# A change to a kernel

A Trainium2 kernel in Tile for eight cores. Each change is traced through the code before it is run; then its result is given, and at the end why.

## The inputs

From the reference program:

~~~python
D_MODEL = 1024
BATCH = 1
SEQ = 1024
DEPTH = 1
GRID_W = 64
CTX_LEN = 256
EPS = 1e-6
N_MOD = 6
F_GROUPS = 8
F_GROUP_DIM = 128
F_WIDTH = F_GROUPS * F_GROUP_DIM
SSD_HEADS = 32
SSD_HEAD_DIM = 64
SSD_INNER = SSD_HEADS * SSD_HEAD_DIM
SSD_GROUPS = 4
SSD_HPG = SSD_HEADS // SSD_GROUPS
SSD_STATE = 128
SSD_BC = SSD_GROUPS * SSD_STATE
SSD_CONV = 3
SSD_CHUNK = 128
XBC_WIDTH = SSD_INNER + 2 * SSD_BC
D_FF = 2816
FFN_CONV = 3
IN_WIDTHS = (F_WIDTH, XBC_WIDTH, SSD_INNER, 2 * SSD_HEADS, D_MODEL, D_MODEL)
IN_TOTAL = F_WIDTH + XBC_WIDTH + SSD_INNER + 2 * SSD_HEADS + 2 * D_MODEL
kernel_name = "hybrid_fnet_ssd_convffn_dit_block"
_first_inputs = setup_float32
_narrow_inputs = setup_float32
~~~

The reference program's inputs, by name, type and shape, before any split over the cores:

~~~text
x: bfloat16 [1, 1024, 1024]
c: bfloat16 [1, 1024]
ctx: bfloat16 [1, 256, 1024]
c_ctx: bfloat16 [1024]
w_mod: bfloat16 [1, 1024, 6144]
b_mod: bfloat16 [1, 6144]
norm1_g: bfloat16 [1, 1024]
w_in: bfloat16 [1, 1024, 8256]
conv_ssd_w: bfloat16 [1, 3, 3072]
conv_ssd_b: bfloat16 [1, 3072]
dt_bias: bfloat16 [1, 2, 32]
a_log: bfloat16 [1, 2, 32]
d_skip: bfloat16 [1, 32]
ssd_norm_g: bfloat16 [1, 2048]
w_fa: bfloat16 [1, 1024, 1024]
w_sb: bfloat16 [1, 2048, 1024]
w_o: bfloat16 [1, 1024, 1024]
norm2_g: bfloat16 [1, 1024]
w_up: bfloat16 [1, 1024, 5632]
conv_ffn_w: bfloat16 [1, 3, 3, 5632]
conv_ffn_b: bfloat16 [1, 5632]
w_down: bfloat16 [1, 2816, 1024]
final_g: bfloat16 [1024]
~~~

## The kernel

This version passes the check below. Parts that the changes do not touch are left out, as marked.

~~~python
import contextlib
import numpy as np
import ml_dtypes
import concourse.bass as bass
from concourse import mybir
BF = mybir.dt.bfloat16
F32 = mybir.dt.float32
AF = mybir.ActivationFunctionType
OP = mybir.AluOpType
CH8 = ("core_a", "core_b", "hbm")
GROUPS = [list(range(8))]
EPS = 1e-6
SYNC = mybir.DependencyInfo(mybir.DependencyClass.Sync, mybir.DependencyReason.DATA)
def input_shard_spec():
    return {"d_skip": (None, CH8)}
def _constants():
    i = np.arange(128)
    eye = np.eye(128)
    le = (i[:, None] <= i[None, :]).astype(np.float64)
    ge = (i[:, None] >= i[None, :]).astype(np.float64)
    gt = (i[:, None] > i[None, :]).astype(np.float64)
    lt = (i[:, None] < i[None, :]).astype(np.float64)
    ones = np.ones((128, 128))
# ... lines 24 to 34 left out
OFF_X, OFF_B, OFF_C, OFF_Z, OFF_DT, OFF_G = 1024, 3072, 3584, 4096, 6144, 6208
FT = [(0, 128), (128, 128), (256, 96)]
def kernel(tc, ins, outs):
    nc = tc.nc
    V, A, G, T, SP = nc.vector, nc.scalar, nc.gpsimd, nc.tensor, nc.sync
# ... lines 40 to 44 left out
    pid = nc.partition_id()
    grp = (pid // 2) * 128
    w_in = ins["w_in"][0].rearrange("(t p) c -> p t c", p=128)
    w_up = ins["w_up"][0].rearrange("(t p) c -> p t c", p=128)
    w_mod = ins["w_mod"][0].rearrange("(t p) c -> p t c", p=128)
    with contextlib.ExitStack() as es:
        wp = es.enter_context(tc.tile_pool(name="wp", bufs=1))
        sb = es.enter_context(tc.tile_pool(name="sb", bufs=1))
        ps = es.enter_context(tc.psum_pool(name="ps", bufs=1))
        es1 = es.enter_context(contextlib.ExitStack())
        p1 = es1.enter_context(tc.tile_pool(name="p1", bufs=1))
        def psum(tag="mm", bufs=5, shape=(128, 512), dt=F32):
            return ps.tile(list(shape), dt, tag=tag, bufs=bufs, name=tag)
        def tpsum():
            return psum(shape=(128, 1024), dt=BF)
        def after(inst, prev):
            tc.add_manual_dep(inst.ins, prev.ins.name, SYNC, reason="issue order")
        def gather(dst, src, stream):
            with tc.collective(replica_groups=GROUPS, shared_outs=[dst], sems=1, stream=stream) as cc:
                (recv,) = cc.sems
                inc = cc.remote_dma_broadcast_einops(dst, src, remote_sem=recv, repeat="R p f -> S p R f")
                cc.wait_inc(recv, inc, acquire=[dst])
        def alltoall(dst, src, stream):
            with tc.collective(replica_groups=GROUPS, shared_outs=[dst], sems=1, stream=stream) as cc:
                (recv,) = cc.sems
                inc = cc.remote_dma_broadcast_einops(dst, src, remote_sem=recv, rearrange="R P S F -> S P R F")
                cc.wait_inc(recv, inc, acquire=[dst])
        ne = [0]
        def evict(dst, src):
            ne[0] += 1
            if ne[0] % 2:
                V.tensor_copy(dst, src)
            else:
                A.copy(dst, src)
        def row128(ap):
            return ap.rearrange("(a b) -> a b", b=128)
        rows = sb.tile([26, 128], BF, name="rows")
        rows2 = sb.tile([14, 128], BF, name="rows2")
        wm = wp.tile([128, 8, 768], BF, name="wm", tag="S1")
        wmA, wmB = wm[:, :, 0:256], wm[:, :, 256:768]
        xown = p1.tile([128, 1024], BF, name="xown", tag="fT")
        cown = p1.tile([32, 1024], BF, name="cown", tag="osb")
        eye_t = sb.tile([128, 128], BF, name="eye_t")
        eye = eye_t[:]
        SP.dma_start(out=wmA, in_=w_mod[:, :, bass.ds(pid * 256, 256)])
        A.dma_start(out=rows[0:8, :], in_=row128(ins["c"][0]))
        A.dma_start(out=rows[8:16, :], in_=row128(ins["c_ctx"][:]))
        A.dma_start(out=rows[16:24, :], in_=row128(ins["norm1_g"][0]))
        SP.dma_start(out=rows[24:26, :], in_=row128(ins["b_mod"][0, bass.ds(pid * 256, 256)]))
        SP.dma_start(out=eye_t[:], in_=eye_d[:])
        SP.dma_start(out=xown[:], in_=ins["x"][0, bass.ds(pid * 128, 128), :])
        SP.dma_start(out=cown[:], in_=ins["ctx"][0, bass.ds(pid * 32, 32), :])
        w1 = wp.tile([128, 8, 896], BF, name="w1", tag="S2")
        wdt = wp.tile([128, 8, 2, 4], BF, name="wdt")
        SP.dma_start(out=w1[:, :, 256:384], in_=w_in[:, :, bass.ds(grp + OFF_B, 128)])
        first_w = SP.dma_start(out=w1[:, :, 0:256], in_=w_in[:, :, bass.ds(pid * 256 + OFF_X, 256)])
        cst = sb.tile([128, 7, 128], BF, name="cst")
        le, ge, gt, lt, ones = (cst[:, j, :] for j in range(5))
        dtb = sb.tile([128, 2, 4], BF, name="dtb")
        alog = sb.tile([128, 2, 4], BF, name="alog")
        dsk = sb.tile([128, 2], BF, name="dsk")
        later = []
# ... lines 107 to 109 left out
        SP.dma_start(out=w1[:, :, 384:512], in_=w_in[:, :, bass.ds(grp + OFF_C, 128)])
        SP.dma_start(out=cst[:].rearrange("p a b -> p (a b)"), in_=cst_d[:])
        crow = sb.tile([4, 512], BF, name="crow")
        cw, cb = ins["conv_ssd_w"][0], ins["conv_ssd_b"]
        for lo, n, off in ((0, 256, pid * 256), (256, 128, grp + 2048), (384, 128, grp + 2560)):
            SP.dma_start(out=crow[0:3, lo:lo + n], in_=cw[:, bass.ds(off, n)])
            SP.dma_start(out=crow[3:4, lo:lo + n], in_=cb[:, bass.ds(off, n)])
        with nc.allow_non_contiguous_dma(reason="small parameters"):
            for d in range(2):
                SP.dma_start(out=dtb[:, d, :], in_=ins["dt_bias"][0, d, bass.ds(pid * 4, 4)].partition_broadcast(128))
                SP.dma_start(out=alog[:, d, :], in_=ins["a_log"][0, d, bass.ds(pid * 4, 4)].partition_broadcast(128))
        later.append(SP.dma_start(out=w1[:, :, 640:896], in_=w_in[:, :, bass.ds(pid * 256 + OFF_Z, 256)]))
        later.append(SP.dma_start(out=w1[:, :, 512:640], in_=w_in[:, :, bass.ds(pid * 128, 128)]))
        with nc.allow_non_contiguous_dma(reason="small parameters"):
            for h in range(4):
                SP.dma_start(out=dsk[64 * (h % 2):64 * (h % 2) + 64, h // 2:h // 2 + 1], in_=ins["d_skip"][0, h:h + 1].partition_broadcast(64))
        SP.dma_start(out=rows2[0:8, :], in_=row128(ins["norm2_g"][0]))
        SP.dma_start(out=rows2[8:12, :], in_=row128(ins["b_mod"][0, bass.ds(pid * 512 + 2048, 512)]))
        SP.dma_start(out=rows2[12:14, :], in_=row128(ins["ssd_norm_g"][0, bass.ds(pid * 256, 256)]))
        tab = wp.tile([128, 8, 2, 512], BF, name="tab", tag="S5")
        wg = [wp.tile([128, 4, 2048], BF, name="wg%d" % q, tag="S%d" % (6 + q)) for q in range(2)]
        for q in range(4):
            later.append(SP.dma_start(out=tab[:, 2 * q:2 * q + 2, :, :].rearrange("p a b c -> p (a b c)"), in_=tab_d[:, 2048 * q:2048 * q + 2048]))
        later.append(SP.dma_start(out=wmB, in_=w_mod[:, :, bass.ds(pid * 512 + 2048, 512)]))
        for q in range(2):
            for u in range(2):
                later.append(SP.dma_start(out=wg[q][:, 2 * u:2 * u + 2, :], in_=w_in[:, 4 * q + 2 * u:4 * q + 2 * u + 2, OFF_G:OFF_G + 2048]))
        mhalf = sb.tile([128, 4], F32, name="mhalf")
        G.memset(mhalf[:], -0.5)
        ssq = sb.tile([128, 2], F32, name="ssq")
        G.memset(ssq[:], 1.0)
        pt = tpsum()
        T.transpose(pt[:, 0:26], rows[:, :], eye[0:26, 0:26])
        cols = sb.tile([128, 26], F32, name="cols")
        V.tensor_copy(cols[:], pt[:, 0:26])
        sil = sb.tile([128, 8, 2], BF, name="sil")
        A.activation(sil[:].rearrange("p t v -> p v t"), pt[:, 0:16].rearrange("p (v t) -> p v t", v=2), AF.Silu)
        pm = psum()
        for j in range(2):
            for t in range(8):
                T.matmul(pm[:, 2 * j:2 * j + 2], wmA[:, t, 128 * j:128 * j + 128], sil[:, t, :], start=(t == 0), stop=(t == 7))
        modA = sb.tile([128, 2, 2], F32, name="modA")
# ... lines 152 to 154 left out
        modsA = sb.tile([128, 8, 4], F32, name="modsA")
        gather(modsA[:], modA[:].rearrange("p j v -> p (j v)"), "m")
        mA = modsA[:].rearrange("p r (j v) -> p (r j) v", v=2)
        sc1 = sb.tile([128, 8, 2], F32, name="sc1")
# ... lines 159 to 161 left out
        rst = sb.tile([128, 2], F32, name="rst")
        jx = p1.tile([128, 1024], BF, name="jx", tag="AB")
# ... lines 164 to 169 left out
        ho = sb.tile([128, 2, 4, 160], BF, name="ho")
        hall = wp.tile([128, 2, 8, 4, 160], BF, name="hall", tag="S4")
        hev = []
        for g in range(2):
# ... lines 174 to 178 left out
            for u in range(4):
# ... lines 180 to 183 left out
                else:
                    A.activation(ho[:, g, u, 32:160], pt[:, 128 * u:128 * u + 128], AF.Identity, scale=sc1[:, t, 0:1], bias=sh1[:, t, 0:1])
                    hev.append(A.activation(ho[:, g, u, 0:32], pt2[:, 32 * u:32 * u + 32], AF.Identity, scale=sc1[:, t, 1:2], bias=sh1[:, t, 1:2]))
            gather(hall[:, g].rearrange("p r u f -> p r (u f)"), ho[:, g].rearrange("p u f -> p (u f)"), "h%d" % g)
        for ld in later:
            after(ld, hev[-1])
        def hslice(t, blk):
            v = hall[:, t // 4, :, t % 4, :]
            return v[:, :, 0:32] if blk == 0 else v[:, 4 * blk - 4:4 * blk, 32:160]
        pt = tpsum()
        for t in range(4):
            T.transpose(pt[:, 4 * t:4 * t + 4], crow[:, 128 * t:128 * t + 128], eye[0:4, 0:4])
        ccol = sb.tile([128, 4, 4], F32, name="ccol")
        after(V.tensor_copy(ccol[:].rearrange("p a b -> p (a b)"), pt[:, 0:16]), hev[-1])
        man = es.enter_context(contextlib.ExitStack())
        man.enter_context(tc.manual_schedule(engines={mybir.EngineType.PE, mybir.EngineType.Activation, mybir.EngineType.DVE}))
        xb = p1.tile([128, 4, 1284], BF, name="xb", tag="xb")
        for lo, n in ((0, 1), (257, 2), (1283, 1)):
            G.memset(xb[:, :, lo:lo + n], 0.0)
        xc = p1.tile([128, 4, 1282], BF, name="xc")
        LAT = 258
        def ctok(c):
            o = 128 * c if c < 2 else LAT + 128 * (c - 2)
            return slice(o, o + 128)
        def proj_mm(ti, blk, p, ts):
            n = 256 if blk == 0 else 512
            for t in ts:
                T.matmul(p[:, :n], w1[:, t, 128 * ti:128 * ti + 128], hslice(t, blk), start=(t == 0), stop=(t == 7))
        def proj_ev(ti, blk, p):
            n = 256 if blk == 0 else 512
            lo = 1 if blk == 0 else 259 + 512 * (blk - 1)
            A.copy(xb[:, ti, lo:lo + n], p[:, :n])
        cvs = {}
        def conv(ti):
            cv = p1.tile([128, 1282], BF, tag="cv", bufs=2, name="cv")
            V.tensor_scalar(cv[:], xb[:, ti, 0:1282], ccol[:, ti, 0:1], None, OP.mult)
            for k in (1, 2):
                tp = p1.tile([128, 1282], BF, tag="tp", bufs=2, name="tp")
                V.tensor_scalar(tp[:], xb[:, ti, k:1282 + k], ccol[:, ti, k:k + 1], None, OP.mult)
                V.tensor_tensor(cv[:], cv[:], tp[:], OP.add)
            cvs[ti] = cv
        def silu(ti):
            return A.activation(xc[:, ti, :], cvs[ti][:], AF.Silu, bias=ccol[:, ti, 3:4])
        BLK = (1, 2, 0)
        pp = {(ti, blk): psum("d", 1) if (ti, blk) == (0, 0) else psum() for ti in (2, 0) for blk in BLK}
        for ti in (2, 0):
            for blk in BLK:
                proj_mm(ti, blk, pp[ti, blk], range(4))
        hcd = p1.tile([128, 8, 256], BF, name="hcd", tag="AB")
        for g in range(2):
            for u in range(4):
                V.tensor_copy(hcd[:, 4 * g + u, :].rearrange("p (r f) -> p r f", r=8), hall[:, g, :, u, 0:32])
        pdt = psum("y", 2)
        for c in (2, 3, 4, 5, 6, 7, 8, 9, 0, 1):
            for t in range(8):
                l = hcd[:, t, 128 * c:128 * c + 128] if c < 2 else hall[:, t // 4, c - 2, t % 4, 32:160]
                T.matmul(pdt[:, 8 * c:8 * c + 8], l, wdt[:, t, :, :].rearrange("p a b -> p (a b)"), start=(t == 0), stop=(t == 7))
        dt = sb.tile([128, 10, 8], F32, name="dt")
        V.tensor_tensor(dt[:], pdt[:, 0:80].rearrange("p (c j) -> p c j", c=10),
                        dtb[:].rearrange("p a b -> p (a b)").unsqueeze(1).to_broadcast([128, 10, 8]), OP.add)
        ab = sb.tile([128, 10, 8], F32, name="ab")
        V.scalar_tensor_tensor(ab[:], dt[:], -1.0, dt[:], OP.mult, OP.max)
        A.preload_act_table_set("natural_log_exp_and_others")
        ea = sb.tile([128, 8], F32, name="ea")
        A.activation(ea[:], alog[:].rearrange("p a b -> p (a b)"), AF.Exp)
        A.activation(ab[:], ab[:], AF.Exp, scale=-1.0)
        A.activation(ab[:], ab[:], AF.Ln, bias=1.0)
        V.tensor_scalar(dt[:], dt[:], 0.0, None, OP.max)
        V.tensor_tensor(dt[:], dt[:], ab[:], OP.add)
        la = sb.tile([128, 10, 8], BF, name="la")
        V.scalar_tensor_tensor(la[:], dt[:], -1.0, ea[:].unsqueeze(1).to_broadcast([128, 10, 8]), OP.mult, OP.mult)
        for ti in (2, 0):
            for blk in BLK:
                proj_mm(ti, blk, pp[ti, blk], range(4, 8))
                proj_ev(ti, blk, pp[ti, blk])
        pd = psum("y", 2)
        la2 = la[:].rearrange("p c j -> p (c j)")
        for k, m in enumerate((gt, lt, ones, le, ge)):
            T.matmul(pd[:, 80 * k:80 * k + 80], m, la2, start=True, stop=True)
        dec = sb.tile([128, 5, 10, 8], F32, name="dec")
        A.activation(dec[:].rearrange("p a c j -> p (a c j)"), pd[:, 0:400], AF.Exp)
        L = p1.tile([128, 8, 2, 512], BF, name="L")
        def decay_rhs(lc):
            out_ = []
            for d in range(2):
                rhs = p1.tile([128, 4, 128], BF, tag="rhs", bufs=2, name="rhs")
                (V, G)[d].tensor_tensor(rhs[:], cst[:, d, :].unsqueeze(1).to_broadcast([128, 4, 128]),
                                        la[:, lc + 2, 4 * d:4 * d + 4].unsqueeze(2).to_broadcast([128, 4, 128]), OP.mult)
                out_.append(rhs)
            return out_
        def decay_mm(lc, d, rhs):
            pD = psum("d", 1)
            T.matmul(pD[:], (gt, lt)[d], rhs[:].rearrange("p h l -> p (h l)"), start=True, stop=True)
            A.activation(L[:, lc, d, :], pD[:], AF.Exp)
        rh = decay_rhs(0)
        conv(2)
        dd = sb.tile([128, 10, 8], F32, name="dd")
        V.tensor_tensor(dd[:, :, 0:4], dt[:, :, 0:4], dec[:, 0, :, 0:4], OP.mult)
        V.tensor_tensor(dd[:, :, 4:8], dt[:, :, 4:8], dec[:, 1, :, 4:8], OP.mult)
        ey = sb.tile([128, 10, 8], F32, name="ey")
        V.tensor_copy(ey[:, :, 0:4], dec[:, 3, :, 0:4])
        V.tensor_copy(ey[:, :, 4:8], dec[:, 4, :, 4:8])
        conv(0)
        pq = {}
        for k, blk in enumerate(BLK):
            pq[blk] = psum()
            proj_mm(1, blk, pq[blk], range(8))
            if k == 0:
                for d in range(2):
                    decay_mm(0, d, rh[d])
                silu(2)
                silu(0)
            proj_ev(1, blk, pq[blk])
        conv(1)
        for k, blk in enumerate(BLK):
            p = psum()
            proj_mm(3, blk, p, range(8))
            proj_ev(3, blk, p)
            if k == 0:
                silu(1)
        zs = p1.tile([128, 2, 1024], BF, name="zs")
        mxi = sb.tile([128, 8, 128], BF, name="mxi")
        mxo = sb.tile([128, 8, 128], BF, name="mxo")
        cols2 = sb.tile([128, 14], F32, name="cols2")
        modB = sb.tile([128, 4], F32, name="modB")
        modsB = sb.tile([128, 8, 4], F32, name="modsB")
        gsc = sb.tile([128, 2], F32, name="gsc")
        mB = modsB[:].rearrange("p r j -> p (r j)")
        sh2 = mB[:, 8:16]
        sc2 = sb.tile([128, 8], F32, name="sc2")
        mrow = sb.tile([128, 2, 1024], BF, name="mrow")
        gate = sb.tile([128, 2048], BF, name="gate")
        def zproj(b, ti):
            p = psum()
            for t in range(8):
                T.matmul(p[:], w1[:, t, 640 + 128 * ti:768 + 128 * ti], hslice(t, 1 + b), start=(t == 0), stop=(t == 7))
                yield
            th = p1.tile([128, 512], BF, tag="w1k", bufs=4, name="th")
            A.activation(th[:], p[:], AF.Tanh, scale=0.5)
            V.scalar_tensor_tensor(zs[:, ti, 512 * b:512 * b + 512], th[:], 1.0, p[:], OP.add, OP.mult)
        def fourier():
            fT = p1.tile([128, 1024], BF, name="fT", tag="fT")
            for b in range(2):
                p = psum()
                for t in range(8):
                    T.matmul(p[:], w1[:, t, 512:640], hslice(t, 1 + b), start=(t == 0), stop=(t == 7))
                    yield
                A.copy(fT[:, 512 * b:512 * b + 512], p[:])
            AB = p1.tile([128, 2, 4, 256], BF, name="AB", tag="AB")
            for par in range(2):
                for b2 in range(2):
                    p = psum()
                    for q in range(2):
                        b = 2 * b2 + q
                        T.matmul(p[:, 256 * q:256 * q + 256], fT[:].rearrange("p (i w) -> p w i", w=2)[:, par, 128 * b:128 * b + 128],
                                 cst[:, 5:7, :].rearrange("p a f -> p (a f)"), start=True, stop=True)
                    A.copy(AB[:, par, 2 * b2:2 * b2 + 2, :].rearrange("p b f -> p (b f)"), p[:])
                    yield
            eo = []
            osb = p1.tile([128, 512], F32, name="osb", tag="osb")
            for par in (1, 0):
                p = psum()
                n = 0
                for b in range(4):
                    for w in range(2):
                        T.matmul(p[:], AB[:, par, b, 128 * w:128 * w + 128], tab[:, 4 * par + b, w, :], start=(n == 0), stop=(n == 7))
                        n += 1
                        yield
                if par == 1:
                    A.copy(osb[:], p[:])
            V.tensor_tensor(mxi[:, 0:4, :], p[:].rearrange("p (s f) -> p s f", s=4), osb[:].rearrange("p (s f) -> p s f", s=4), OP.add)
            V.tensor_tensor(mxi[:, 4:8, :], p[:].rearrange("p (s f) -> p s f", s=4), osb[:].rearrange("p (s f) -> p s f", s=4), OP.subtract)
            alltoall(mxo[:], mxi[:], "f")
        def modulationB():
            pt = tpsum()
            T.transpose(pt[:, 0:14], rows2[:, :], eye[0:14, 0:14])
            V.tensor_copy(cols2[:], pt[:, 0:14])
            V.tensor_scalar(gsc[:], cols2[:, 12:14], 0.5, None, OP.mult)
            pm = psum()
            for j in range(4):
                for t in range(8):
                    T.matmul(pm[:, j:j + 1], wmB[:, t, 128 * j:128 * j + 128], sil[:, t, 0:1], start=(t == 0), stop=(t == 7))
                yield
            V.tensor_tensor(modB[:], pm[:, 0:4], cols2[:, 8:12], OP.add)
            gather(modsB[:], modB[:], "m")
        def mod_rows():
            V.tensor_scalar(sc2[:], mB[:, 16:24], 1.0, None, OP.add)
            V.tensor_tensor(sc2[:], sc2[:], cols2[:, 0:8], OP.mult)
            for v, base in ((0, 0), (1, 24)):
                for b in range(2):
                    dg = p1.tile([128, 4, 128], BF, tag="w1k", bufs=4, name="dg")
                    G.tensor_tensor(dg[:], eye.unsqueeze(1).to_broadcast([128, 4, 128]),
                                    mB[:, base + 4 * b:base + 4 * b + 4].unsqueeze(2).to_broadcast([128, 4, 128]), OP.mult)
                    p = psum()
                    T.matmul(p[:], ones, dg[:].rearrange("p a f -> p (a f)"), start=True, stop=True)
                    yield
                    A.copy(mrow[:, v, 512 * b:512 * b + 512], p[:])
        def gates(q):
            p = psum()
            for t in range(8):
                T.matmul(p[:], ho[:, t // 4, t % 4, 32:160], wg[t // 4][:, t % 4, 512 * q:512 * q + 512], start=(t == 0), stop=(t == 7))
                yield
            A.activation(gate[:, 512 * q:512 * q + 512], p[:], AF.Tanh, scale=0.5)
            V.tensor_scalar(gate[:, 512 * q:512 * q + 512], gate[:, 512 * q:512 * q + 512], 0.5, 0.5, OP.mult, OP.add)
        def fillers():
            yield from zproj(0, 0)
            yield from zproj(0, 1)
            yield from fourier()
            yield from modulationB()
            yield from zproj(1, 0)
            yield from zproj(1, 1)
            yield from gates(0)
            yield from gates(1)
            yield from mod_rows()
            yield from gates(2)
            yield from gates(3)
        fl = fillers()
        def fill(n):
            for _ in range(n):
                next(fl, None)
        tok = p1.tile([128, 10, 384], BF, name="tok")
        tc_order = (0, 1, 2, 9, 3, 8, 4, 7, 5, 6)
        def tok_chunk(c):
            pt = tpsum()
            for j in (2, 0, 1):
                T.transpose(pt[:, 128 * j:128 * j + 128], xc[:, j, ctok(c)], eye)
            A.copy(tok[:, c, :], pt[:, 0:384])
        xds = {}
        def make_xd(lc):
            c = lc + 2
            xd = p1.tile([128, 2, 4, 64], BF, tag="xd", bufs=3, name="xd")
            G.tensor_tensor(xd[:], tok[:, c, 0:256].rearrange("p (h q) -> p h q", h=4).unsqueeze(1).to_broadcast([128, 2, 4, 64]),
                            dt[:, c, :].rearrange("p (d h) -> p d h", d=2).unsqueeze(3).to_broadcast([128, 2, 4, 64]), OP.mult)
            xds[lc] = xd
        fill(8)
        for c in tc_order[0:2]:
            tok_chunk(c)
        conv(3)
        Hs = p1.tile([128, 2, 8, 256], BF, name="Hs", tag="xb")
        pch = [psum("y", 2) for _ in range(2)]
        order = (list(range(10)), [1, 0] + list(range(9, 1, -1)))
        xdd = {}
        def make_xdd(i):
            for d in range(2):
                c = order[d][i]
                x_ = p1.tile([128, 4, 64], BF, tag="xdd%d" % d, bufs=2, name="xdd")
                (V, G)[d].tensor_tensor(x_[:], tok[:, c, 0:256].rearrange("p (h q) -> p h q", h=4),
                                        dd[:, c, 4 * d:4 * d + 4].unsqueeze(2).to_broadcast([128, 4, 64]), OP.mult)
                xdd[i, d] = x_
        make_xdd(0)
        rh = None
        for i in range(9):
            ph = [pch[d][:, 256 * (i % 2):256 * (i % 2) + 256] for d in range(2)]
            for d in range(2):
                T.matmul(ph[d], tok[:, order[d][i], 256:384], xdd[i, d][:].rearrange("p h q -> p (h q)"), start=True, stop=(i == 0))
            if i > 0:
                t1s = []
                for d in range(2):
                    t1 = p1.tile([128, 4, 64], BF, tag="t1", bufs=4, name="t1")
                    V.tensor_tensor(t1[:], pch[d][:, 256 * ((i - 1) % 2):256 * ((i - 1) % 2) + 256].rearrange("p (h q) -> p h q", h=4),
                                    dec[:, 2, order[d][i], 4 * d:4 * d + 4].unsqueeze(2).to_broadcast([128, 4, 64]), OP.mult)
                    t1s.append(t1)
            for c in tc_order[2 + 2 * i:4 + 2 * i]:
                tok_chunk(c)
            if i == 1:
                silu(3)
            if i >= 1 and i % 2 == 1:
                rh = decay_rhs((i + 1) // 2)
            if i < 8:
                make_xdd(i + 1)
            fill(3 if i else 2)
            if i > 0:
                for d in range(2):
                    T.matmul(ph[d], eye, t1s[d][:].rearrange("p h q -> p (h q)"), start=False, stop=True)
                for d in range(2):
                    A.copy(Hs[:, d, i - 1, :], ph[d])
            fill(2)
            if i >= 1:
                decay_mm((i + 1) // 2, (i + 1) % 2, rh[(i + 1) % 2])
            if i >= 6:
                make_xd(i - 6)
        ddiag = sb.tile([128, 2, 128], BF, name="ddiag")
        for t in range(2):
            G.tensor_scalar(ddiag[:, t, :], eye, dsk[:, t:t + 1], None, OP.mult)
        ysi = sb.tile([128, 8, 256], BF, name="ysi")
        ssi = sb.tile([128, 8, 1], F32, name="ssi")
        def chunk_a(lc):
            c = lc + 2
            tk = ctok(c)
            psc = psum()
            T.matmul(psc[:, 0:128], xc[:, 2, tk], xc[:, 3, tk], start=True, stop=True)
            Sm = p1.tile([128, 2, 128], BF, tag="Sm", bufs=2, name="Sm")
            V.tensor_tensor(Sm[:], psc[:, 0:128].unsqueeze(1).to_broadcast([128, 2, 128]), cst[:, 0:2, :], OP.mult)
            po = psum()
            for d in range(2):
                T.matmul(po[:, 256 * d:256 * d + 256], xc[:, 3, tk], Hs[:, d, lc if d == 0 else 7 - lc, :], start=True, stop=True)
            Gm = p1.tile([128, 2, 4, 128], BF, tag="cv", bufs=2, name="Gm")
            V.tensor_tensor(Gm[:], L[:, lc].rearrange("p d (h l) -> p d h l", h=4), Sm[:].unsqueeze(2).to_broadcast([128, 2, 4, 128]), OP.mult)
            yo = p1.tile([128, 2, 256], BF, tag="tp", bufs=2, name="yo")
            V.tensor_tensor(yo[:].rearrange("p d (h q) -> p (d h) q", h=4), po[:].rearrange("p (j q) -> p j q", j=8),
                            ey[:, c, :].unsqueeze(2).to_broadcast([128, 8, 64]), OP.mult)
            return Gm, yo
        def chunk_b(lc, py, Gm, yo):
            col = slice(128 * (lc % 4), 128 * (lc % 4) + 128)
            for d in range(2):
                for h in range(4):
                    T.matmul(py[h // 2][64 * (h % 2):64 * (h % 2) + 64, col], xds[lc][:, d, h, :], Gm[:, d, h, :], start=False, stop=False, skip_group_check=True)
                for tt in range(2):
                    T.matmul(py[tt][:, col], yo[:, d, 128 * tt:128 * tt + 128], eye, start=False, stop=(d == 1), skip_group_check=True)
        def half_out(half, py):
            pq = psum()
            sqs = []
            for tt in range(2):
                yz = p1.tile([128, 512], BF, tag="w1k", bufs=4, name="yz")
                V.tensor_tensor(yz[:], py[tt][:], zs[:, tt, 512 * half:512 * half + 512], OP.mult)
                sq = p1.tile([128, 512], BF, tag="w1k", bufs=4, name="sq")
                A.activation(sq[:], yz[:], AF.Square, scale=0.5)
                V.tensor_scalar(ysi[:, 4 * half:4 * half + 4, 128 * tt:128 * tt + 128], yz[:].rearrange("p (s f) -> p s f", s=4), gsc[:, tt:tt + 1], None, OP.mult)
                sqs.append(sq)
            for s in range(4):
                for tt in range(2):
                    T.matmul(pq[:, s:s + 1], sqs[tt][:, 128 * s:128 * s + 128], ones[:, 0:1], start=(tt == 0), stop=(tt == 1))
            V.tensor_copy(ssi[:, 4 * half:4 * half + 4, :], pq[:, 0:4].unsqueeze(2))
        nxt = chunk_a(0)
        for lc in range(8):
            half = lc // 4
            if lc % 4 == 0:
                py = [psum("y", 2) for _ in range(2)]
                for tt in range(2):
                    T.matmul(py[tt][:], ddiag[:, tt, :], xc[:, tt, LAT + 512 * half:LAT + 512 * half + 512], start=True, stop=False, skip_group_check=True)
            cur = nxt
            if lc < 7:
                nxt = chunk_a(lc + 1)
            if lc < 3:
                rh = decay_rhs(lc + 5)
            fill(4)
            chunk_b(lc, py, *cur)
            if lc < 5:
                make_xd(lc + 3)
            if lc < 3:
                for d in range(2):
                    decay_mm(lc + 5, d, rh[d])
            if lc % 4 == 3:
                half_out(half, py)
        fill(200)
        man.close()
        es1.close()
        p2 = es.enter_context(tc.tile_pool(name="p2", bufs=1, reuse_waits="tile"))
        wfa = wp.tile([128, 8, 1024], BF, name="wfa", tag="S4")
        wsb = [wp.tile([128, 8, 1024], BF, name="wsb%d" % q, tag="S%d" % (1 + q)) for q in range(2)]
        wsb_v = ins["w_sb"][0].rearrange("(t p) c -> p t c", p=128)
        wfa_v = ins["w_fa"][0].rearrange("(t p) c -> p t c", p=128)
        for u in range(2):
            SP.dma_start(out=wfa[:, 4 * u:4 * u + 4, :], in_=wfa_v[:, 4 * u:4 * u + 4, :])
# ... lines 538 to 540 left out
        wo = wp.tile([128, 8, 1024], BF, name="wo", tag="S5")
        SP.dma_start(out=wo[:], in_=ins["w_o"][0].rearrange("(t p) c -> p t c", p=128))
        rv = p2.tile([128, 8, 256], BF, name="rv")
        rvs_t = p2.tile([128, 8, 1], F32, name="rvs")
        alltoall(rv[:], ysi[:], "a")
        alltoall(rvs_t[:], ssi[:], "m")
        x_sb = p2.tile([128, 1024], BF, name="x_sb")
        SP.dma_start(out=x_sb[:], in_=ins["x"][0, bass.ds(pid * 128, 128), :])
        frow = p2.tile([10, 704], BF, name="frow")
        fw = ins["conv_ffn_w"][0].rearrange("a b c -> (a b) c")
        for q in range(2):
            SP.dma_start(out=frow[0:9, 352 * q:352 * q + 352], in_=fw[:, bass.ds(pid * 352 + 2816 * q, 352)])
            SP.dma_start(out=frow[9:10, 352 * q:352 * q + 352], in_=ins["conv_ffn_b"][:, bass.ds(pid * 352 + 2816 * q, 352)])
        wup = p2.tile([128, 8, 2, 352], BF, name="wup")
        for q in range(2):
            SP.dma_start(out=wup[:, :, q, :], in_=w_up[:, :, bass.ds(pid * 352 + 2816 * q, 352)])
        fg = p2.tile([128, 1024], BF, name="fg")
        SP.dma_start(out=fg[:], in_=ins["final_g"][:].partition_broadcast(128))
        vv = p2.tile([128, 4], F32, name="vv")
        rvs = rvs_t[:].rearrange("p (g u) k -> p g (u k)", u=2)
        V.tensor_tensor(vv[:], rvs[:, :, 0], rvs[:, :, 1], OP.add)
        V.tensor_scalar(vv[:], vv[:], 1.0 / 512, EPS, OP.mult, OP.add)
        rs = p2.tile([128, 4], F32, name="rs")
        G.tensor_tensor(rs[:], vv[:], mhalf[:], OP.pow)
        mg = p2.tile([128, 1024], BF, name="mg", tag="mgl")
        mgT = p2.tile([128, 8, 128], BF, name="mgT")
        t2s = []
        for b in range(2):
            sl = slice(512 * b, 512 * b + 512)
            pf = psum()
            for t in range(8):
                T.matmul(pf[:], mxo[:, t, :], wfa[:, t, sl], start=(t == 0), stop=(t == 7))
            t2 = p2.tile([128, 512], BF, tag="t2", bufs=2, name="t2")
# ... lines 574 to 576 left out
        for b in range(2):
            sl = slice(512 * b, 512 * b + 512)
            acc = None
            for g in range(4):
# ... lines 581 to 584 left out
                nacc = p2.tile([128, 512], F32, tag="bacc", bufs=2, name="bacc")
# ... lines 586 to 590 left out
            t3 = p2.tile([128, 512], BF, tag="t3", bufs=2, name="t3")
# ... lines 592 to 601 left out
        lat = p2.tile([128, 1024], F32, name="lat")
        s2 = sb.tile([128, 2], F32, name="s2")
        r2 = sb.tile([128, 1], F32, name="r2")
        for b in range(2):
# ... lines 606 to 608 left out
            jk = p2.tile([128, 512], BF, tag="jk", name="jk")
            A.activation(jk[:], lat[:, sl], AF.Square, accum_out=s2[:, b:b + 1])
        def rstd2(s, r):
            V.tensor_tensor(r[:], s[:, 0:1], s[:, 1:2], OP.add)
            V.tensor_scalar(r[:], r[:], 1.0 / 1024, EPS, OP.mult, OP.add)
            G.tensor_tensor(r[:], r[:], mhalf[:, 0:1], OP.pow)
        rstd2(s2, r2)
        l2 = p2.tile([128, 1024], BF, name="l2", tag="mgl")
        h2 = p2.tile([128, 8, 128], BF, name="h2")
        h2a = wp.tile([128, 2, 8, 4, 128], BF, name="h2a", tag="S4")
        for b in range(2):
            sl = slice(512 * b, 512 * b + 512)
            V.tensor_scalar(l2[:, sl], lat[:, sl], r2[:, 0:1], None, OP.mult)
            pt = tpsum()
            for u in range(4):
                t = 4 * b + u
                T.transpose(pt[:, 128 * u:128 * u + 128], l2[:, 128 * t:128 * t + 128], eye)
                if t % 2 == 0:
                    V.tensor_scalar(h2[:, t, :], pt[:, 128 * u:128 * u + 128], sc2[:, t:t + 1], sh2[:, t:t + 1], OP.mult, OP.add)
                else:
                    A.activation(h2[:, t, :], pt[:, 128 * u:128 * u + 128], AF.Identity, scale=sc2[:, t:t + 1], bias=sh2[:, t:t + 1])
            gather(h2a[:, b].rearrange("p r t f -> p r (t f)"), h2[:, 4 * b:4 * b + 4, :].rearrange("p t f -> p (t f)"), "h%d" % b)
        wd_v = ins["w_down"][0].rearrange("(r k) c -> k r c", r=8)
        wdn = []
        for j, (lo, n) in enumerate(FT):
            w = wp.tile([128, 8, 1024], BF, name="wdn%d" % j, tag=("S6", "S7", "S1")[j])
            for u in range(2):
                SP.dma_start(out=w[:n, 4 * u:4 * u + 4, :], in_=wd_v[lo:lo + n, 4 * u:4 * u + 4, :])
            wdn.append(w)
        pt = tpsum()
        for q in range(2):
            for j, (lo, n) in enumerate(FT):
                T.transpose(pt[:n, 10 * (3 * q + j):10 * (3 * q + j) + 10], frow[:, 352 * q + lo:352 * q + lo + n], eye[0:10, 0:10])
        fcol = sb.tile([128, 6, 10], F32, name="fcol")
        for g in range(6):
            n = FT[g % 3][1]
            V.tensor_copy(fcol[:n, g, :], pt[:n, 10 * g:10 * g + 10])
        fdiag = p2.tile([128, 2, 9, 96], BF, name="fdiag")
        for q in range(2):
            for k in range(9):
                G.tensor_scalar(fdiag[:96, q, k, :], eye[:96, :96], fcol[:96, 3 * q + 2, k:k + 1], None, OP.mult)
        img = wp.tile([128, 6, 18, 66], BF, name="img", tag="S2")
# ... lines 651 to 654 left out
        f_in = [p2.tile([128, 8, 128], BF, name="f_in%d" % j) for j in range(3)]
        f_out = [p2.tile([128, 8, 128], BF, name="f_out%d" % j) for j in range(3)]
        G.memset(f_in[2][96:128, :, :], 0.0)
        uc = {}
        for j, (lo, n) in enumerate(FT):
            ups = {(q, b): psum() for q in range(2) for b in range(2)}
            for ts in ((range(4), range(4, 8)) if j == 0 else (range(8),)):
                for (q, b), p in ups.items():
                    for t in ts:
                        T.matmul(p[:n, :], wup[:, t, q, lo:lo + n], h2a[:, t // 4, 4 * b:4 * b + 4, t % 4, :], start=(t == 0), stop=(t == 7))
            for q in range(2):
                g = 3 * q + j
                for b in range(2):
                    p = ups[q, b]
                    A.copy(img[:n, g, 1 + 8 * b:9 + 8 * b, 1:65], p[:n, :].rearrange("p (r w) -> p r w", w=64))
                if j < 2:
                    acc = p2.tile([128, 16, 64], BF, tag="acc", bufs=2, name="acc")
                    for k in range(9):
                        v = img[:, g, k // 3:k // 3 + 16, k % 3:k % 3 + 64]
                        if k == 0:
                            V.tensor_scalar(acc[:], v, fcol[:, g, 0:1], fcol[:, g, 9:10], OP.mult, OP.add)
                            continue
                        tp = p2.tile([128, 16, 64], BF, tag="tp", bufs=3, name="tp")
                        if k % 2:
                            A.activation(tp[:], v, AF.Copy, scale=fcol[:, g, k:k + 1])
                        else:
                            V.tensor_scalar(tp[:], v, fcol[:, g, k:k + 1], None, OP.mult)
                        V.tensor_tensor(acc[:], acc[:], tp[:], OP.add)
                    uc[g] = acc
            if j < 2:
                sg = p2.tile([128, 8, 128], BF, tag="sg", bufs=1, name="sg")
                A.activation(sg[:], uc[j][:].rearrange("p (s a) w -> p s (a w)", a=2), AF.Silu)
                V.tensor_tensor(f_in[j][:], sg[:], uc[3 + j][:].rearrange("p (s a) w -> p s (a w)", a=2), OP.mult)
            else:
                for b in range(2):
# ... lines 690 to 697 left out
                    sg2 = p2.tile([128, 512], BF, tag="sg2", bufs=2, name="sg2")
# ... lines 699 to 702 left out
        fin = p2.tile([128, 1024], BF, name="fin")
        s3 = sb.tile([128, 2], F32, name="s3")
        r3 = sb.tile([128, 1], F32, name="r3")
        pw = [psum("y", 2) for _ in range(2)]
        for j, (lo, n) in enumerate(FT):
# ... lines 708 to 710 left out
        for b in range(2):
            sl = slice(512 * b, 512 * b + 512)
            t4 = p2.tile([128, 512], F32, tag="t4", bufs=2, name="t4")
            V.tensor_tensor(t4[:], pw[b][:], mrow[:, 1, sl], OP.mult)
            V.tensor_tensor(lat[:, sl], t4[:], lat[:, sl], OP.add)
            jk = p2.tile([128, 512], BF, tag="jk", name="jk")
# ... lines 717 to 719 left out
        oall = wp.tile([128, 8, 1024], BF, name="oall", tag="S5")
# ... lines 721 to 725 left out
~~~

## The check

Each version is built for the chip and then run in the instruction-level simulator with its race detector on. The run must end, and the outputs must be finite and agree with the reference within bounds. A version can fail by a data race, a semaphore race, a deadlock, NaN or inf, wrong values, a read of memory that it has not written, or a refusal by the build. The simulator fills memory that was never written with NaN and refuses most reads of bytes that still belong to an earlier tile. Tile gives a tile its slot at its first write; tiles of one tag take their slots in the order in which the code first writes them, while other ready work may be reordered; a deadlock over slots is found when the kernel is built. The race detector takes semaphore waits and drains, with what follows from them, as order. Queue order serves between TensorE's matmuls and transposes, except in the row-tile case below; on another engine it does not order a compute instruction's write after an earlier compute instruction's read, whatever the distance. It also counts as data races, when nothing orders them, two engines on one PSUM bank and 32-partition quadrant, reads included; two matmuls from different row tiles of one tiling mode into one bank and quadrant; and two Pool instructions in which different Q7 cores both read or both write the same 16 partitions, the cores being counted from each operand's start partition. A wait on an engine's compute instruction covers its earlier compute instructions. Most reads of SBUF or PSUM bytes last written under another tensor's name are refused, padding included.

## Change 1, to the kernel above

~~~diff
--- before.py
+++ after.py
@@ -134,6 +134,8 @@
         for q in range(2):
             for u in range(2):
                 later.append(SP.dma_start(out=wg[q][:, 2 * u:2 * u + 2, :], in_=w_in[:, 4 * q + 2 * u:4 * q + 2 * u + 2, OFF_G:OFF_G + 2048]))
+        man = es.enter_context(contextlib.ExitStack())
+        man.enter_context(tc.manual_schedule(engines={mybir.EngineType.PE, mybir.EngineType.Activation, mybir.EngineType.DVE}))
         mhalf = sb.tile([128, 4], F32, name="mhalf")
         G.memset(mhalf[:], -0.5)
         ssq = sb.tile([128, 2], F32, name="ssq")
@@ -194,9 +196,7 @@
         for t in range(4):
             T.transpose(pt[:, 4 * t:4 * t + 4], crow[:, 128 * t:128 * t + 128], eye[0:4, 0:4])
         ccol = sb.tile([128, 4, 4], F32, name="ccol")
-        after(V.tensor_copy(ccol[:].rearrange("p a b -> p (a b)"), pt[:, 0:16]), hev[-1])
-        man = es.enter_context(contextlib.ExitStack())
-        man.enter_context(tc.manual_schedule(engines={mybir.EngineType.PE, mybir.EngineType.Activation, mybir.EngineType.DVE}))
+        V.tensor_copy(ccol[:].rearrange("p a b -> p (a b)"), pt[:, 0:16])
         xb = p1.tile([128, 4, 1284], BF, name="xb", tag="xb")
         for lo, n in ((0, 1), (257, 2), (1283, 1)):
             G.memset(xb[:, :, lo:lo + n], 0.0)
@@ -243,10 +243,11 @@
                         dtb[:].rearrange("p a b -> p (a b)").unsqueeze(1).to_broadcast([128, 10, 8]), OP.add)
         ab = sb.tile([128, 10, 8], F32, name="ab")
         V.scalar_tensor_tensor(ab[:], dt[:], -1.0, dt[:], OP.mult, OP.max)
-        A.preload_act_table_set("natural_log_exp_and_others")
+        pl = A.preload_act_table_set("natural_log_exp_and_others")
+        after(pl, hev[-1])
         ea = sb.tile([128, 8], F32, name="ea")
-        A.activation(ea[:], alog[:].rearrange("p a b -> p (a b)"), AF.Exp)
-        A.activation(ab[:], ab[:], AF.Exp, scale=-1.0)
+        after(A.activation(ea[:], alog[:].rearrange("p a b -> p (a b)"), AF.Exp), pl)
+        after(A.activation(ab[:], ab[:], AF.Exp, scale=-1.0), pl)
         A.activation(ab[:], ab[:], AF.Ln, bias=1.0)
         V.tensor_scalar(dt[:], dt[:], 0.0, None, OP.max)
         V.tensor_tensor(dt[:], dt[:], ab[:], OP.add)
@@ -261,12 +262,12 @@
         for k, m in enumerate((gt, lt, ones, le, ge)):
             T.matmul(pd[:, 80 * k:80 * k + 80], m, la2, start=True, stop=True)
         dec = sb.tile([128, 5, 10, 8], F32, name="dec")
-        A.activation(dec[:].rearrange("p a c j -> p (a c j)"), pd[:, 0:400], AF.Exp)
+        dec_i = A.activation(dec[:].rearrange("p a c j -> p (a c j)"), pd[:, 0:400], AF.Exp)
         L = p1.tile([128, 8, 2, 512], BF, name="L")
         def decay_rhs(lc):
             out_ = []
             for d in range(2):
-                rhs = p1.tile([128, 4, 128], BF, tag="rhs", bufs=2, name="rhs")
+                rhs = p1.tile([128, 4, 128], BF, tag="rhs", bufs=4, name="rhs")
                 (V, G)[d].tensor_tensor(rhs[:], cst[:, d, :].unsqueeze(1).to_broadcast([128, 4, 128]),
                                         la[:, lc + 2, 4 * d:4 * d + 4].unsqueeze(2).to_broadcast([128, 4, 128]), OP.mult)
                 out_.append(rhs)
@@ -284,22 +285,21 @@
         V.tensor_copy(ey[:, :, 0:4], dec[:, 3, :, 0:4])
         V.tensor_copy(ey[:, :, 4:8], dec[:, 4, :, 4:8])
         conv(0)
-        pq = {}
+        for d in range(2):
+            decay_mm(0, d, rh[d])
         for k, blk in enumerate(BLK):
-            pq[blk] = psum()
-            proj_mm(1, blk, pq[blk], range(8))
+            p = psum()
+            proj_mm(1, blk, p, range(8))
+            proj_ev(1, blk, p)
             if k == 0:
-                for d in range(2):
-                    decay_mm(0, d, rh[d])
                 silu(2)
-                silu(0)
-            proj_ev(1, blk, pq[blk])
         conv(1)
+        silu(0)
         for k, blk in enumerate(BLK):
             p = psum()
             proj_mm(3, blk, p, range(8))
             proj_ev(3, blk, p)
-            if k == 0:
+            if k == 1:
                 silu(1)
         zs = p1.tile([128, 2, 1024], BF, name="zs")
         mxi = sb.tile([128, 8, 128], BF, name="mxi")
@@ -386,12 +386,11 @@
             A.activation(gate[:, 512 * q:512 * q + 512], p[:], AF.Tanh, scale=0.5)
             V.tensor_scalar(gate[:, 512 * q:512 * q + 512], gate[:, 512 * q:512 * q + 512], 0.5, 0.5, OP.mult, OP.add)
         def fillers():
-            yield from zproj(0, 0)
-            yield from zproj(0, 1)
+            for b in range(2):
+                for ti in range(2):
+                    yield from zproj(b, ti)
             yield from fourier()
             yield from modulationB()
-            yield from zproj(1, 0)
-            yield from zproj(1, 1)
             yield from gates(0)
             yield from gates(1)
             yield from mod_rows()
@@ -407,18 +406,20 @@
             pt = tpsum()
             for j in (2, 0, 1):
                 T.transpose(pt[:, 128 * j:128 * j + 128], xc[:, j, ctok(c)], eye)
-            A.copy(tok[:, c, :], pt[:, 0:384])
+            if c < 2:
+                A.copy(tok[:, c, :], pt[:, 0:384])
+            else:
+                V.tensor_copy(tok[:, c, :], pt[:, 0:384])
         xds = {}
         def make_xd(lc):
             c = lc + 2
-            xd = p1.tile([128, 2, 4, 64], BF, tag="xd", bufs=3, name="xd")
+            xd = p1.tile([128, 2, 4, 64], BF, tag="xd", bufs=2, name="xd")
             G.tensor_tensor(xd[:], tok[:, c, 0:256].rearrange("p (h q) -> p h q", h=4).unsqueeze(1).to_broadcast([128, 2, 4, 64]),
                             dt[:, c, :].rearrange("p (d h) -> p d h", d=2).unsqueeze(3).to_broadcast([128, 2, 4, 64]), OP.mult)
             xds[lc] = xd
         fill(8)
         for c in tc_order[0:2]:
             tok_chunk(c)
-        conv(3)
         Hs = p1.tile([128, 2, 8, 256], BF, name="Hs", tag="xb")
         pch = [psum("y", 2) for _ in range(2)]
         order = (list(range(10)), [1, 0] + list(range(9, 1, -1)))
@@ -431,7 +432,8 @@
                                         dd[:, c, 4 * d:4 * d + 4].unsqueeze(2).to_broadcast([128, 4, 64]), OP.mult)
                 xdd[i, d] = x_
         make_xdd(0)
-        rh = None
+        conv(3)
+        silu(3)
         for i in range(9):
             ph = [pch[d][:, 256 * (i % 2):256 * (i % 2) + 256] for d in range(2)]
             for d in range(2):
@@ -445,26 +447,27 @@
                     t1s.append(t1)
             for c in tc_order[2 + 2 * i:4 + 2 * i]:
                 tok_chunk(c)
-            if i == 1:
-                silu(3)
-            if i >= 1 and i % 2 == 1:
-                rh = decay_rhs((i + 1) // 2)
             if i < 8:
                 make_xdd(i + 1)
-            fill(3 if i else 2)
+            if 1 <= i < 8:
+                decay_mm(i, 0, rh[0])
+            fill(3 if i else 6)
             if i > 0:
                 for d in range(2):
                     T.matmul(ph[d], eye, t1s[d][:].rearrange("p h q -> p (h q)"), start=False, stop=True)
                 for d in range(2):
                     A.copy(Hs[:, d, i - 1, :], ph[d])
+            if 1 <= i < 8:
+                decay_mm(i, 1, rh[1])
+            if i < 7:
+                rh = decay_rhs(i + 1)
             fill(2)
-            if i >= 1:
-                decay_mm((i + 1) // 2, (i + 1) % 2, rh[(i + 1) % 2])
-            if i >= 6:
-                make_xd(i - 6)
+            if i >= 7:
+                make_xd(i - 7)
         ddiag = sb.tile([128, 2, 128], BF, name="ddiag")
         for t in range(2):
-            G.tensor_scalar(ddiag[:, t, :], eye, dsk[:, t:t + 1], None, OP.mult)
+            dg_i = G.tensor_scalar(ddiag[:, t, :], eye, dsk[:, t:t + 1], None, OP.mult)
+            after(dg_i, dec_i)
         ysi = sb.tile([128, 8, 256], BF, name="ysi")
         ssi = sb.tile([128, 8, 1], F32, name="ssi")
         def chunk_a(lc):
@@ -491,18 +494,21 @@
                 for tt in range(2):
                     T.matmul(py[tt][:, col], yo[:, d, 128 * tt:128 * tt + 128], eye, start=False, stop=(d == 1), skip_group_check=True)
         def half_out(half, py):
-            pq = psum()
             sqs = []
             for tt in range(2):
                 yz = p1.tile([128, 512], BF, tag="w1k", bufs=4, name="yz")
                 V.tensor_tensor(yz[:], py[tt][:], zs[:, tt, 512 * half:512 * half + 512], OP.mult)
                 sq = p1.tile([128, 512], BF, tag="w1k", bufs=4, name="sq")
                 A.activation(sq[:], yz[:], AF.Square, scale=0.5)
-                V.tensor_scalar(ysi[:, 4 * half:4 * half + 4, 128 * tt:128 * tt + 128], yz[:].rearrange("p (s f) -> p s f", s=4), gsc[:, tt:tt + 1], None, OP.mult)
-                sqs.append(sq)
+                sqs.append((yz, sq))
+            for tt in range(2):
+                V.tensor_scalar(ysi[:, 4 * half:4 * half + 4, 128 * tt:128 * tt + 128], sqs[tt][0][:].rearrange("p (s f) -> p s f", s=4), gsc[:, tt:tt + 1], None, OP.mult)
+            return sqs
+        def half_sum(half, sqs):
+            pq = psum()
             for s in range(4):
                 for tt in range(2):
-                    T.matmul(pq[:, s:s + 1], sqs[tt][:, 128 * s:128 * s + 128], ones[:, 0:1], start=(tt == 0), stop=(tt == 1))
+                    T.matmul(pq[:, s:s + 1], sqs[tt][1][:, 128 * s:128 * s + 128], ones[:, 0:1], start=(tt == 0), stop=(tt == 1))
             V.tensor_copy(ssi[:, 4 * half:4 * half + 4, :], pq[:, 0:4].unsqueeze(2))
         nxt = chunk_a(0)
         for lc in range(8):
@@ -514,17 +520,16 @@
             cur = nxt
             if lc < 7:
                 nxt = chunk_a(lc + 1)
-            if lc < 3:
-                rh = decay_rhs(lc + 5)
-            fill(4)
+            fill(3)
             chunk_b(lc, py, *cur)
-            if lc < 5:
-                make_xd(lc + 3)
-            if lc < 3:
-                for d in range(2):
-                    decay_mm(lc + 5, d, rh[d])
-            if lc % 4 == 3:
-                half_out(half, py)
+            if lc < 6:
+                make_xd(lc + 2)
+            if lc == 3:
+                sqs = half_out(0, py)
+                fill(5)
+            if lc == 5:
+                half_sum(0, sqs)
+        half_sum(1, half_out(1, py))
         fill(200)
         man.close()
         es1.close()
@@ -545,7 +550,7 @@
         alltoall(rv[:], ysi[:], "a")
         alltoall(rvs_t[:], ssi[:], "m")
         x_sb = p2.tile([128, 1024], BF, name="x_sb")
-        SP.dma_start(out=x_sb[:], in_=ins["x"][0, bass.ds(pid * 128, 128), :])
+        gated = [SP.dma_start(out=x_sb[:], in_=ins["x"][0, bass.ds(pid * 128, 128), :])]
         frow = p2.tile([10, 704], BF, name="frow")
         fw = ins["conv_ffn_w"][0].rearrange("a b c -> (a b) c")
         for q in range(2):
@@ -553,12 +558,14 @@
             SP.dma_start(out=frow[9:10, 352 * q:352 * q + 352], in_=ins["conv_ffn_b"][:, bass.ds(pid * 352 + 2816 * q, 352)])
         wup = p2.tile([128, 8, 2, 352], BF, name="wup")
         for q in range(2):
-            SP.dma_start(out=wup[:, :, q, :], in_=w_up[:, :, bass.ds(pid * 352 + 2816 * q, 352)])
+            gated.append(SP.dma_start(out=wup[:, :, q, :], in_=w_up[:, :, bass.ds(pid * 352 + 2816 * q, 352)]))
         fg = p2.tile([128, 1024], BF, name="fg")
-        SP.dma_start(out=fg[:], in_=ins["final_g"][:].partition_broadcast(128))
+        gated.append(SP.dma_start(out=fg[:], in_=ins["final_g"][:].partition_broadcast(128)))
         vv = p2.tile([128, 4], F32, name="vv")
         rvs = rvs_t[:].rearrange("p (g u) k -> p g (u k)", u=2)
-        V.tensor_tensor(vv[:], rvs[:, :, 0], rvs[:, :, 1], OP.add)
+        vv_i = V.tensor_tensor(vv[:], rvs[:, :, 0], rvs[:, :, 1], OP.add)
+        for ld in gated:
+            after(ld, vv_i)
         V.tensor_scalar(vv[:], vv[:], 1.0 / 512, EPS, OP.mult, OP.add)
         rs = p2.tile([128, 4], F32, name="rs")
         G.tensor_tensor(rs[:], vv[:], mhalf[:], OP.pow)
@@ -629,11 +636,15 @@
                     A.activation(h2[:, t, :], pt[:, 128 * u:128 * u + 128], AF.Identity, scale=sc2[:, t:t + 1], bias=sh2[:, t:t + 1])
             gather(h2a[:, b].rearrange("p r t f -> p r (t f)"), h2[:, 4 * b:4 * b + 4, :].rearrange("p t f -> p (t f)"), "h%d" % b)
         wd_v = ins["w_down"][0].rearrange("(r k) c -> k r c", r=8)
-        wdn = []
+        wdn, late = [], []
         for j, (lo, n) in enumerate(FT):
             w = wp.tile([128, 8, 1024], BF, name="wdn%d" % j, tag=("S6", "S7", "S1")[j])
             for u in range(2):
-                SP.dma_start(out=w[:n, 4 * u:4 * u + 4, :], in_=wd_v[lo:lo + n, 4 * u:4 * u + 4, :])
+                ld = SP.dma_start(out=w[:n, 4 * u:4 * u + 4, :], in_=wd_v[lo:lo + n, 4 * u:4 * u + 4, :])
+                if j == 0:
+                    after(ld, vv_i)
+                else:
+                    late.append(ld)
             wdn.append(w)
         pt = tpsum()
         for q in range(2):
@@ -666,7 +677,9 @@
                 g = 3 * q + j
                 for b in range(2):
                     p = ups[q, b]
-                    A.copy(img[:n, g, 1 + 8 * b:9 + 8 * b, 1:65], p[:n, :].rearrange("p (r w) -> p r w", w=64))
+                    im_i = A.copy(img[:n, g, 1 + 8 * b:9 + 8 * b, 1:65], p[:n, :].rearrange("p (r w) -> p r w", w=64))
+                    while late:
+                        after(late.pop(), im_i)
                 if j < 2:
                     acc = p2.tile([128, 16, 64], BF, tag="acc", bufs=2, name="acc")
                     for k in range(9):
~~~

### Trace

1. The diff in order, without judgement.
   - `manual_schedule` opens before `mhalf`, so PE, Activation and DVE keep program order from there; the edge from the `ccol` copy to `hev[-1]` goes.
   - `pl` names the table preload, with edges `hev[-1]`→`pl`→two Exps; `dec_i` names the `dec` Exp.
   - `rhs` goes from 2 to 4 slots.
   - `decay_mm(0, d)` moves ahead of projection 1; `silu(2)`, `silu(0)` and `silu(1)` move.
   - `fillers` runs all four `zproj` before `fourier` and `modulationB`.
   - `tok` eviction goes to DVE for c ≥ 2; `xd` goes from 3 to 2 slots.
   - `conv(3)` and `silu(3)` move; `decay_mm(i, d)` and `decay_rhs(i + 1)` are redistributed; fills become 6 and 2 at i = 0; `make_xd` starts at i = 7.
   - `ddiag` gains an edge on `dec_i`.
   - `half_out` is split into `half_out` and `half_sum`; the lc loop uses `fill(3)`, and `fill(5)` after `half_out(0)`.
   - `gated` loads and the `wdn0` loads wait on `vv_i`; the `late` loads wait on `im_i`.

2. Early manual order. Does an instruction wait on something later in its own queue? The `ccol` chain is the transposes of `crow`, then the DVE copy; its input is an SP load that is not in `later`. The edge `after(pl, hev[-1])` is Activation on an earlier Activation instruction. Lines 174 to 183 are partly left out; the printed ones show pt written by transposes before the copies. No cycle shows.

3. `rhs` with 4 slots. `rh = decay_rhs(0)` is used by `decay_mm(0, 0)` and `decay_mm(0, 1)`. At i = 0 `decay_rhs(1)` is made; at i = 1 `decay_mm(1, 0, rh[0])` and `decay_mm(1, 1, rh[1])` precede `decay_rhs(2)`. At i = 6 `decay_rhs(7)` is made, and i = 7 uses it. `L[:, 0..7]` is all written before `chunk_a(7)`. Growth is 2 × 1024 bytes per partition, against one `xd` slot given back (2 × 4 × 64 × 2 = 1024), so net 1 KiB. The total cannot be formed from the printed part.

4. `cv` with 2 slots. The order is conv(2), conv(0), conv(1), conv(3). conv(1) reuses the slot of conv(2), whose reader `silu(2)` is issued at k == 0 before it. conv(3) reuses that of conv(0); `silu(0)` precedes it. `Hs` on tag `xb` is first written at i = 1, after conv(3) has read `xb`. Chunk transposes read `xc[:, 0:3]` only, so the late `silu(3)` is enough; `chunk_a` first reads `xc[:, 3]` after the loop. Closed.

5. `xd` with 2 slots. i = 7 makes xd 0, i = 8 makes xd 1, and after `chunk_b(lc)` xd lc + 2 is made, so xd 2 takes the slot that `chunk_b(0)` has read. Made up to 7 at lc = 5. Closed.

6. Fillers. `fill(n)` advances the generator n yields, so what each consumer reads depends on the count. Yields in the new order:
   - `zproj`: 8 each, `for t in range(8)` with one yield, four of them: 1 to 32.
   - `fourier`: 2 × 8 = 16 (33 to 48), then one per (par, b2) = 4 (49 to 52), then 2 × 4 × 2 = 16 (53 to 68). After yield 68 come the two `mxi` writes and the `alltoall`, with no yield.
   - `modulationB`: transposes, `cols2` copy and `V.tensor_scalar(gsc[:], cols2[:, 12:14], ...)` run before its first yield, which is 69. So `gsc` is issued on the 69th `next`.

7. Calls to `next`, by hand. `fill(8)` before the chunks: 8. i = 0: `fill(6)` and `fill(2)`: 16. i = 1: 3 + 2: 21. i = 8 is the last of eight such trips: 16 + 40 = 56. lc = 0: 59; lc = 1: 62; lc = 2: 65; lc = 3: 68. No other call to `fill` stands between.

8. Question: is `gsc` written when `half_out(0, py)` is reached at lc == 3? The lines are `chunk_b(lc, py, *cur)`, `make_xd`, then `sqs = half_out(0, py)` and only then `fill(5)`. At that point 68 `next` calls have run and the generator rests at `fourier`'s last yield. `half_out` issues `V.tensor_scalar(ysi[...], sqs[tt][0]..., gsc[:, tt:tt + 1], None, OP.mult)`. The only writer of `gsc` is in `modulationB`, issued by the 69th `next`, inside the following `fill(5)`.

9. Against the earlier count: there fills gave 8 + 4 + 40 + 16 = 68 by the same point, but `zproj` twice (16) and `fourier` (36) ended at yield 52, so `gsc` came on the 53rd call. The reorder moves it to the 69th. The counts agree with the passing code and place the fault in the new order plus the position of `fill(5)`.

10. Could another write or the scheduler mend it? `gsc` is declared just before, `sb.tile([128, 2], F32, name="gsc")`, with no memset, and the region between declaration and use is printed. DVE is in the manual engine set, so the read stays ahead of the write on DVE. A dependency tracker sees the later write as a write after a read; it cannot make the read wait for it. The read therefore takes a tile with no written bytes, on every schedule.

11. The remaining places, briefly.
    - `zs` for half 0 is done on the 17th call. For half 1 it is done on the 33rd.
    - `w1k`: `half_out(0)` holds 4 slots until `half_sum(0)` at lc == 5. By then 68 + 5 + 6 = 79 calls have run, inside `gates(0)` and `gates(1)`; `mod_rows`, which takes `w1k`, starts at 89. No slot cycle.
    - DVE for `tok` reads PSUM and writes SBUF as bf16, which the Trainium skill's PSUM page allows for reads.
    - `gated`: `vv_i` needs `rvs_t` from `ssi`, none of which depends on `x_sb`, `wup` or `fg`. The `late` list is drained at the first `im_i`, which needs `wup` and `h2a`, not `wdn`. No cycle.

12. Weighing. One certain fault stands: the scaling in `half_out(0)` reads `gsc` one filler step before its first write. Since the check refuses a read of unwritten memory, that comes ahead of NaN spreading into `ysi`. The forecast is a failure by a read of memory never written.

Verdict before the run: it reads memory that it has not written, or goes out of bounds (chance of passing: 4 in 100).

### Result

The version read memory that it had not written, or went out of bounds.

~~~text
concourse.bass_interp.WorkerFailure: Worker process crashed during simulation: 1 (exit code 1), 2 (exit code 1), 3 (exit code 1), 4 (exit code 1), 5 (exit code 1), 6 (exit code 1), 7 (exit code 1), 8 (exit code 1)
Worker 1 raised RuntimeError: Attempt to read data for sbuf tensor gsc_560 (id: 62) accessed memory that's uninitialized
(The other workers' errors are in this exception's `raised`, and on stderr.)
~~~

## Trying a fix

Steps 7 and 8 found this: the message's uninitialized `gsc_560` is the `gsc` that `half_out(0, py)` reads after 68 calls, while call 69 writes it inside the later `fill(5)`. One of those five calls has to precede `half_out`; the filler order and total can stay.

~~~diff
--- before.py
+++ after.py
@@ -526,6 +526,7 @@
                 make_xd(lc + 2)
             if lc == 3:
+                fill(1)
                 sqs = half_out(0, py)
-                fill(5)
+                fill(4)
             if lc == 5:
                 half_sum(0, sqs)
~~~

Call 69 now issues the `cols2` copy and the `gsc` scaling on DVE before `half_out(0, py)` reads `gsc`. The total stays 73 after lc == 3, so later filler positions and the `w1k` uses do not move, and no space is added. The new order needs only one filler PSUM tile open across `half_out`, which takes none. The remaining risk is a fault in the untested second phase, with its `gated` and `late` loads. Chance of passing: 85 in 100.

The patched version passed the check.

The run confirms that issuing call 69 before `half_out` cures the read; the patched version was not run on a chip. Nothing is undone, but the `mxi` writes, the `alltoall` and the first `modulationB` group now come before `half_out(0, py)`, so one filler step fewer follows it. "One of those five calls has to precede" is too strong: issuing the `rows2` transpose, the `cols2` copy and the `gsc` line ahead of the fillers would also put the write first.

## Why change 1 failed

The rule that decides is that a generator-driven line is issued only when its `next` call runs, and that a read issued before a write cannot wait for that write, with `manual_schedule` or without it. Before the change the write was issued on call 53 and the read after call 68, and that order protected the read.

A chip would be harmed as well: half 0 of `ysi` would be scaled by leftover bytes.

The trace in hindsight. Step 8 decided it, resting on the counts of steps 6 and 7, which recount correctly, as does step 9's 53rd call. The patched version's pass agrees with them.

Step 11 is false in two places. "`half_out(0)` holds 4 slots until `half_sum(0)`": the two `yz` tiles are last read by the `ysi` scaling inside `half_out`, so only the two `sq` tiles are held until then. "79 calls have run, inside `gates(0)` and `gates(1)`": `modulationB` ends at yield 72 and `gates(0)` spans 73 to 80, so call 79 lies in `gates(0)` alone. The conclusion that `mod_rows` starts at call 89 stands.

Step 2 is false where it says that the printed part of lines 174 to 183 shows `pt` written by transposes: only `for u in range(4):` is printed there, so that point rested on left-out lines. It does not bear on `gsc`.

To carry over. When a change reorders generator-driven filler work, or moves fills or a consumer, count the `next` calls up to each consumer and compare them with the call that issues the producer, because a write issued later cannot serve a read issued earlier, whatever the schedule.
